# A change to a kernel

A Trainium2 kernel in Tile for eight cores. Each change is traced through the code before it is run; then its result is given, and at the end why.

## The inputs

From the reference program:

~~~python
D_MODEL = 1024
BATCH = 1
SEQ = 512
DEPTH = 2
N_A_LAYERS = DEPTH // 2
N_B_LAYERS = DEPTH - N_A_LAYERS
GDN_HEADS = 8
GDN_DK = 128
GDN_DV = 128
D_QK = GDN_HEADS * GDN_DK
D_VA = GDN_HEADS * GDN_DV
GDN_CONV_CH = 2 * D_QK + D_VA
GDN_IN = 2 * D_QK + 2 * D_VA + 2 * GDN_HEADS
CONV_WIDTH = 4
CHUNK = 64
MLA_HEADS = 8
Q_LORA = 512
KV_LORA = 256
D_NOPE = 128
D_ROPE = 64
D_V = 128
ROPE_THETA = 10000.0
Q_BLOCK = 128
N_EXPERTS = 64
TOP_K = 8
N_GROUPS = 8
TOPK_GROUPS = 4
D_EXPERT = 256
D_SHARED = 256
ROUTED_SCALE = 2.5
EXPERT_BLOCK = 128
DN_ALPHA = (2 * DEPTH) ** 0.25
DN_BETA = (8 * DEPTH) ** -0.25
EPS = 1e-6
LN_EPS = 1e-5
F32 = jnp.float32
kernel_name = 'yoco_gdn_mla_moe_deepnorm'
~~~

The reference program's inputs, by name, type and shape, before any split over the cores:

~~~text
x: bfloat16 [1, 512, 1024]
a_w_in: bfloat16 [1, 1024, 4112]
a_conv_w: bfloat16 [1, 4, 3072]
a_A_log: bfloat16 [1, 8]
a_dt_bias: bfloat16 [1, 8]
a_onorm_w: bfloat16 [1, 128]
a_w_out: bfloat16 [1, 1024, 1024]
b_w_dq: bfloat16 [1, 1024, 512]
b_qnorm_w: bfloat16 [1, 512]
b_w_uq: bfloat16 [1, 512, 1536]
b_w_o: bfloat16 [1, 1024, 1024]
kv_w_dkv: bfloat16 [1024, 320]
kv_norm_w: bfloat16 [256]
kv_w_ukv: bfloat16 [256, 2048]
ln1_g: bfloat16 [2, 1024]
ln1_b: bfloat16 [2, 1024]
ln2_g: bfloat16 [2, 1024]
ln2_b: bfloat16 [2, 1024]
moe_w_router: bfloat16 [2, 1024, 64]
moe_router_bias: bfloat16 [2, 64]
moe_w_gate: bfloat16 [2, 64, 1024, 256]
moe_w_up: bfloat16 [2, 64, 1024, 256]
moe_w_down: bfloat16 [2, 64, 256, 1024]
moe_ws_gate: bfloat16 [2, 1024, 256]
moe_ws_up: bfloat16 [2, 1024, 256]
moe_ws_down: bfloat16 [2, 256, 1024]
~~~

## The kernel

This version passes the check below. Parts that the changes do not touch are left out, as marked.

~~~python
import ml_dtypes
import numpy as np
from concourse import mybir
import concourse.bass as bass
from concourse.kernels.custom_comms.mesh import (
    tile_mesh_allgather_device,
    tile_mesh_alltoall_device,
)
AXES = ("core_a", "core_b", "hbm")
GROUPS = [list(range(8))]
DT = mybir.dt
BF, F16, F32 = DT.bfloat16, DT.float16, DT.float32
Alu = mybir.AluOpType
AF = mybir.ActivationFunctionType
AX = mybir.AxisListType
ALPHA = 4.0 ** 0.25
EPS = 1e-6
LN_EPS = 1e-5
NEG = -1e30
NBUF = 7
CAP = 128
MAXP = 4
def input_shard_spec():
    return {
        "a_A_log": (None, AXES),
        "a_dt_bias": (None, AXES),
        "b_w_uq": (None, None, AXES),
        "kv_w_ukv": (None, AXES),
        "moe_w_gate": (None, AXES, None, None),
        "moe_w_up": (None, AXES, None, None),
        "moe_w_down": (None, AXES, None, None),
    }
def _mask_pack():
    p = np.arange(128)
    j, i = p[:, None], p[None, :]
    m_eq = np.where(i >= j, 0.0, NEG)
    m_el = np.where(i > j, 0.0, NEG)
    m_ca = np.where(i <= j, 0.0, NEG)
    lv = []
    for l in range(7):
        b = 1 << l
        lv.append(-((j // (2 * b) == i // (2 * b)) & ((j // b) % 2 == 0) & ((i // b) % 2 == 1)).astype(np.float32))
    sel = [np.repeat((p % 8 == n)[:, None].astype(np.float32), 128, 1) for n in range(8)]
    return np.concatenate([m_eq, m_el, m_ca] + lv + sel, 1).astype(ml_dtypes.bfloat16)
def _parity_pack():
    p, r = np.arange(128)[:, None], np.arange(8)[None, :]
    return np.where(p // 64 == r % 2, 2.5, 0.0).astype(np.float32)
def _rope_pack():
    inv = 1.0 / (10000.0 ** (np.arange(0, 64, 2, dtype=np.float32) / 64))
    ang = (np.arange(512, dtype=np.float32)[:, None] * inv[None, :]).astype(np.float32)
    cos, sin = np.cos(ang).T, np.sin(ang).T
    return np.concatenate([cos, cos, -sin, sin], 0).astype(np.float32)
def kernel(tc, ins, outs):
    nc = tc.nc
    V, S, G, T, D = nc.vector, nc.scalar, nc.gpsimd, nc.tensor, nc.sync
    pid_d = nc.sync.partition_id()
    pid_v = nc.vector.partition_id()
    def bc(ap, shape):
        return ap.to_broadcast(shape)
    def wview(t):
        return t.rearrange("(k p) c -> p k c", p=128)
    with tc.sbuf_pool(name="main", bufs=1) as pool, tc.psum_pool(name="ps", bufs=4) as psum:
        uid = [0]
        SYNC = mybir.DependencyInfo(mybir.DependencyClass.Sync, mybir.DependencyReason.DATA)
        def load(out, in_, after=None, **kw):
            i = D.dma_start(out=out, in_=in_, **kw)
            if after is not None:
                tc.add_manual_dep(i.ins, after.ins.name, SYNC, reason="keep bulk loads off the exchanges")
            return i
        def sb(shape, dt, name):
            return pool.tile(shape, dt, name=name)
        one_tag = [False]
        def ps(shape=(128, 512), dt=F32, tag=None):
            uid[0] += 1
            tag = tag or ("ps" if one_tag[0] else ("ps", "pp", "pq", "pp")[uid[0] % 4])
            return psum.tile(list(shape), dt, name="ps%d" % uid[0], tag=tag, bufs=4 if tag == "pp" else 2)
        S.preload_act_table_set("natural_log_exp_and_others")
        x_tok = pool.tile([128, 4, 1024], BF, name="x_tok", tag="xa")
        w_in = wview(ins["a_w_in"][0])
# ... lines 80 to 82 left out
        wq = pool.tile([128, 8, 4, 128], BF, name="w_in_qkvz", tag="yr")
        def load_w(n):
            D.dma_start(out=wq[:, :, n, :], in_=w_in[:, :, bass.ds(pid_d * 128 + n * 1024, 128)])
        load_w(1)
        for n in range(2):
            D.dma_start(out=wab[:, :, n:n + 1], in_=w_in[:, :, bass.ds(pid_d + 4096 + 8 * n, 1)],
                        allow_slow_non_contiguous=True)
        sc2 = sb([128, 2], BF, "sc2")
        D.dma_start(out=sc2[:, 0:1], in_=ins["a_A_log"][0:1, 0:1].to_broadcast([128, 1]))
        D.dma_start(out=sc2[:, 1:2], in_=ins["a_dt_bias"][0:1, 0:1].to_broadcast([128, 1]))
        convw = sb([128, 3, 4], BF, "convw")
        cw = ins["a_conv_w"][0].rearrange("w c -> c w")
        for n in range(3):
            D.dma_start(out=convw[:, n, :], in_=cw[bass.ds(pid_d * 128 + n * 1024, 128), :],
                        allow_slow_non_contiguous=True)
        load_w(0)
        msk = sb([128, 18, 128], BF, "msk")
        D.dma_start(out=msk[:].rearrange("p a b -> p (a b)"), in_=nc.inline_tensor(_mask_pack(), name="mpack")[:, :])
        load_w(2)
        load_w(3)
        parb = sb([128, 8], F32, "parb")
        D.dma_start(out=parb[:], in_=nc.inline_tensor(_parity_pack(), name="ppack")[:, :])
# ... lines 105 to 110 left out
        w_out = pool.tile([128, 8, 1024], BF, name="w_out", tag="wo")
# ... lines 112 to 118 left out
        def load_shared(l, after=None):
            o = moe_w[l]
            o["router"] = pool.tile([128, 8, 64], BF, name="w_router%d" % l, tag="router")
            load(o["router"][:], wview(ins["moe_w_router"][l]), after)
            o["rbias"] = pool.tile([128, 64], BF, name="rbias%d" % l)
            load(o["rbias"][:], ins["moe_router_bias"][l:l + 1, :].to_broadcast([128, 64]), after)
            o["sg"] = pool.tile([128, 8, 256], BF, name="sg%d" % l, tag="sg")
            o["su"] = pool.tile([128, 8, 256], BF, name="su%d" % l, tag="su")
            o["sd"] = pool.tile([128, 2, 1024], BF, name="sd%d" % l, tag="sd")
            load(o["sg"][:], wview(ins["moe_ws_gate"][l]), after)
            load(o["su"][:], wview(ins["moe_ws_up"][l]), after)
            load(o["sd"][:], wview(ins["moe_ws_down"][l]), after)
        def load_experts(l, es, after=None):
            o = moe_w[l]
            for e in es:
                gu = pool.tile([128, 8, 512], BF, name="gu%d_%d" % (e, l), tag="wgu", bufs=NBUF)
                load(gu[:, :, 0:256], wview(ins["moe_w_gate"][l, e]), after)
                load(gu[:, :, 256:512], wview(ins["moe_w_up"][l, e]), after)
                wd = pool.tile([128, 2, 1024], BF, name="wd%d_%d" % (e, l), tag="wd", bufs=NBUF)
                load(wd[:], wview(ins["moe_w_down"][l, e]), after)
                o["gu", e] = gu
                o["d", e] = wd
# ... lines 141 to 150 left out
        V.tensor_scalar(id_bf[:], dif[:], 0.0, None, op0=Alu.is_equal)
        id_h = sb([128, 128], F16, "id_h")
        V.tensor_scalar(id_h[:], dif[:], 0.0, None, op0=Alu.is_equal)
        V.tensor_scalar(idf_t[:], dif[:], 0.0, None, op0=Alu.is_equal)
        triu_t = sb([128, 128], F32, "triu_t")
# ... lines 156 to 165 left out
        G.memset(mean_bf[:], 1.0 / 1024)
        one_bf = sb([128, 128], BF, "one_bf")
        G.memset(one_bf[:], 1.0)
        one_h = sb([128, 128], F16, "one_h")
        G.memset(one_h[:], 1.0)
# ... lines 171 to 180 left out
        xds = [nc.dram_tensor("xdram%d" % l, [640, 1024], F16) for l in range(2)]
        yds = [nc.dram_tensor("ydram%d" % l, [640, 1024], F16) for l in range(2)]
        epsc = sb([128, 4], F32, "epsc")
        G.memset(epsc[:, 0:1], EPS)
        G.memset(epsc[:, 1:2], LN_EPS)
        G.memset(epsc[:, 2:3], 1.0)
        G.memset(epsc[:, 3:4], float(np.log(128.0 ** -0.5)))
        sc2f = sb([128, 2], F32, "sc2f")
        V.tensor_copy(sc2f[:], sc2[:])
        cwf = sb([128, 3, 4], F32, "cwf")
        V.tensor_copy(cwf[:], convw[:])
        diag = sb([128, 3, 4, 128], BF, "diag")
        def zero_fill(l, after=None):
            load(xds[l][0:128, :], zer[:], after)
            for a in range(5):
                load(yds[l][a * 128:(a + 1) * 128, :], zer[:], after)
        zero_fill(0)
        stage = [tc.sbuf_pool(name="gdn", bufs=1)]
        cur = [stage[0].__enter__()]
        def sb(shape, dt, name):
            return cur[0].tile(shape, dt, name=name)
        def next_stage(nm):
            stage[0].__exit__(None, None, None)
            stage[0] = tc.sbuf_pool(name=nm, bufs=1)
            cur[0] = stage[0].__enter__()
        man = tc.manual_schedule(engines={mybir.EngineType.Activation})
        man.__enter__()
        xT = sb([128, 8, 512], BF, "xT")
        for a in range(4):
            for hh in range(2):
                p = ps([128, 4, 128], BF)
                for k in range(4):
                    T.transpose(p[:, k, :], x_tok[:, a, (hh * 4 + k) * 128:(hh * 4 + k + 1) * 128], id_bf[:])
                (V.tensor_copy if hh else S.copy)(xT[:, hh * 4:hh * 4 + 4, a * 128:(a + 1) * 128], p[:])
        hT = pool.tile([128, 8, 64], F32, name="hT_x", tag="h", bufs=2)
        V.tensor_copy(hT[:], xT[:, :, bass.ds(pid_v * 64, 64)])
        def proj(n):
            p = ps()
            for k in range(8):
                T.matmul(p[:], lhsT=wq[:, k, n, :], rhs=xT[:, k, :], start=(k == 0), stop=(k == 7))
            return conv_in(n, p)
        def conv_in(n, p):
            for w in range(4):
                V.tensor_scalar(diag[:, n, w, :], id_bf[:], cwf[:, n, w:w + 1], None, op0=Alu.mult)
            pr = cur[0].tile([128, 516], F16, name="proj%d" % n, tag="proj", bufs=2)
            G.memset(pr[:, 0:3], 0.0)
            V.tensor_copy(pr[:, 3:515], p[:])
            return pr
        def conv(n, pr):
            p2 = ps()
            for w in range(4):
                T.matmul(p2[:], lhsT=diag[:, n, w, :], rhs=pr[:, w:w + 512], start=(w == 0), stop=(w == 3))
            o = sb([128, 512], F16, "qkv%d" % n)
            S.activation(o[:], p2[:], AF.Silu)
            return o
        pr1 = proj(1)
        pab = ps([128, 4, 2])
        for c in range(4):
            for k in range(8):
                T.matmul(pab[:, c, :], lhsT=xT[:, k, c * 128:(c + 1) * 128], rhs=wab[:, k, :], start=(k == 0), stop=(k == 7))
        y = sb([128, 2, 4], F32, "y_ab")
        V.tensor_scalar(y[:, 0, :], pab[:, :, 0], sc2f[:, 1:2], None, op0=Alu.add)
        V.tensor_scalar(y[:, 1, :], pab[:, :, 1], -1.0, None, op0=Alu.mult)
        ny = sb([128, 2, 4], F32, "ny")
        ex = sb([128, 2, 4], F32, "ex")
        expA = sb([128, 1], F32, "expA")
        S.activation(expA[:], sc2f[:, 0:1], AF.Exp)
        S.activation(ny[:], y[:], AF.Abs)
        S.activation(ex[:], ny[:], AF.Exp, scale=-1.0)
        lse = sb([128, 2, 4], F32, "lse")
        S.activation(lse[:], ex[:], AF.Ln, bias=epsc[:, 2:3])
        sp = sb([128, 2, 4], F32, "sp")
        V.scalar_tensor_tensor(sp[:], y[:], 0.0, lse[:], op0=Alu.max, op1=Alu.add)
        gl = sb([128, 4], F32, "gl")
        V.tensor_scalar(gl[:], sp[:, 0, :], expA[:, 0:1], -1.0, op0=Alu.mult, op1=Alu.mult)
        pr0 = proj(0)
        pg = ps([128, 2, 4])
        T.matmul(pg[:, 0, :], lhsT=triu, rhs=gl[:], start=True, stop=True)
        T.matmul(pg[:, 1, :], lhsT=onesf, rhs=gl[:], start=True, stop=True)
# ... lines 260 to 269 left out
        V.tensor_copy(spl[:, 1, :], rem[:, 0, :])
        V.tensor_tensor(rem[:, 1, :], rem[:, 0, :], spl[:, 1, :], op=Alu.subtract)
        V.tensor_copy(spl[:, 2, :], rem[:, 1, :])
        prow3 = ps([24, 128], BF)
        T.transpose(prow3[:], spl[:].rearrange("p a b -> p (a b)"), id_bf[:])
        rows3 = sb([24, 128], BF, "rows3")
        V.tensor_copy(rows3[:], prow3[:])
        cols = sb([128, 4, 4], F32, "cols")
        CLR, CKD, CGL, CB = 0, 1, 2, 3
        V.tensor_copy(cols[:, CLR, :], rw[:, 0, :])
        V.tensor_tensor(cols[:, CKD, :], gg[:, 1, :], gg[:, 0, :], op=Alu.subtract)
        V.tensor_copy(cols[:, CGL, :], gg[:, 1, :])
        V.tensor_scalar(cols[:, CB, :], sp[:, 1, :], -1.0, None, op0=Alu.mult)
        ng = sb([128, 4], F32, "ng")
        V.tensor_scalar(ng[:], gg[:, 0, :], -1.0, None, op0=Alu.mult)
        pEL, pEQ, pRQ = ps(), ps(), ps()
        mbc = lambda n: bc(msk_bf[:, n:n + 1, :], [128, 4, 128])
        T.matmul(pEL[:], lhsT=id_bf[:], rhs=mbc(1), start=True, stop=False)
        for c in range(4):
            cs = slice(c * 128, (c + 1) * 128)
            T.matmul(pEL[:, cs], lhsT=sel8[0:24, c, :], rhs=rows3[:], start=False, stop=(c == 3))
        T.matmul(pEQ[:], lhsT=id_bf[:], rhs=mbc(0), start=True, stop=False)
        for c in range(4):
            cs = slice(c * 128, (c + 1) * 128)
            T.matmul(pEQ[:, cs], lhsT=sel8[0:24, 4 + c, :], rhs=rows3[:], start=False, stop=(c == 3))
        for c in range(4):
            cs = slice(c * 128, (c + 1) * 128)
            T.matmul(pRQ[:, cs], lhsT=sel8[0:24, 4 + c, :], rhs=rows3[:], start=True, stop=True)
        S.preload_act_table_set("silu_and_others")
        kT = conv(1, pr1)
        sqk = cur[0].tile([128, 512], BF, name="sqk", tag="sq")
        V.tensor_tensor(sqk[:], kT[:], kT[:], op=Alu.mult)
        pnk = ps()
        T.matmul(pnk[:], lhsT=one_bf[:], rhs=sqk[:], start=True, stop=True)
        qT = conv(0, pr0)
        sqq = cur[0].tile([128, 512], BF, name="sqq", tag="sq")
        V.tensor_tensor(sqq[:], qT[:], qT[:], op=Alu.mult)
        pnq = ps()
        T.matmul(pnq[:], lhsT=one_bf[:], rhs=sqq[:], start=True, stop=True)
        S.preload_act_table_set("natural_log_exp_and_others")
        rn = cur[0].tile([128, 2, 512], F32, name="rn")
        rn16 = sb([128, 2, 512], F16, "rn16")
        S.activation(rn[:, 0, :], pnk[:], AF.Ln, bias=epsc[:, 0:1])
        S.activation(rn16[:, 0, :], rn[:, 0, :], AF.Exp, scale=-0.5)
        ecol = sb([128, 4, 4], F32, "ecol")
        S.activation(ecol[:], cols[:], AF.Exp)
        EL = sb([128, 512], F16, "EL")
        EQ = sb([128, 512], F16, "EQ")
        RQ = sb([128, 512], F16, "RQ")
        for c in range(4):
            cs = slice(c * 128, (c + 1) * 128)
            S.activation(EL[:, cs], pEL[:, cs], AF.Exp, bias=ng[:, c:c + 1])
        kn = sb([128, 512], F16, "kn")
        V.tensor_tensor(kn[:], kT[:], rn16[:, 0, :], op=Alu.mult)
        S.activation(rn[:, 1, :], pnq[:], AF.Ln, bias=epsc[:, 0:1])
        S.activation(rn16[:, 1, :], rn[:, 1, :], AF.Exp, scale=-0.5, bias=epsc[:, 3:4])
        pKK = ps()
        for c in range(4):
            cs = slice(c * 128, (c + 1) * 128)
            T.matmul(pKK[:, cs], lhsT=kn[:, cs], rhs=kn[:, cs], start=True, stop=True)
        LT = sb([128, 4, 128], F16, "LT")
        V.tensor_tensor(LT[:].rearrange("p a b -> p (a b)"), pKK[:], EL[:], op=Alu.mult)
        for c in range(4):
            cs = slice(c * 128, (c + 1) * 128)
            S.activation(EQ[:, cs], pEQ[:, cs], AF.Exp, bias=ng[:, c:c + 1])
        S.activation(RQ[:], pRQ[:], AF.Exp)
        ltall = pool.tile([128, 7, 4, 128], F16, name="ltall", tag="xa")
        lts = []
        def level_mask(l, eng):
            t = ltall[:, l]
            eng.tensor_tensor(t, LT[:], bc(lvm[:, l:l + 1, :], [128, 4, 128]), op=Alu.mult)
            lts.append(t)
        level_mask(0, V)
        level_mask(1, V)
        for l in range(2, 7):
            level_mask(l, G)
        one_tag[0] = True
        halves = (slice(0, 2), slice(2, 4))
        pA = [ps([128, 2, 128], tag="pp") for _ in halves]
        pT_ = [ps([128, 2, 128], tag="pp") for _ in halves]
        A, Tm = [None, None], [None, None]
        def snap(dst, src, l, q, nm, eng):
            t = cur[0].tile([128, 2, 128], F16, name="%s_%d_%d" % (nm, l, q), tag="%s%d" % (nm, q), bufs=2)
            (S.copy if eng is S else eng.tensor_copy)(t[:], src[:])
            dst[q] = t
        for q, h_ in enumerate(halves):
            id2 = bc(id_h[:].unsqueeze(1), [128, 2, 128])
            T.matmul(pT_[q][:], lhsT=id_h[:], rhs=id2, start=True, stop=False)
            T.matmul(pA[q][:], lhsT=id_h[:], rhs=id2, start=True, stop=False)
            for i in range(2):
                T.matmul(pT_[q][:, i, :], lhsT=lts[0][:, q * 2 + i, :], rhs=id_h[:], start=False, stop=(i == 1))
            T.matmul(pA[q][:], lhsT=id_h[:], rhs=lts[0][:, h_, :], start=False, stop=True)
            snap(Tm, pT_[q], 0, q, "Tm", S)
            snap(A, pA[q], 0, q, "Am", V)
        def fill(l):
            if l in (1, 2):
                for k in range(4 * l - 4, 4 * l):
                    T.matmul(hold("vp")[:], lhsT=wq[:, k, 2, :], rhs=xT[:, k, :], start=(k == 0), stop=(k == 7))
                if l == 2:
                    vp.append(conv_in(2, hold("vp")))
            elif l == 3:
                vp.append(conv(2, vp[0]))
            elif l in (4, 5):
                for c in range(2 * l - 8, 2 * l - 6):
                    for k in range(8):
                        T.matmul(hold("z", [128, 4, 128])[:, c, :], lhsT=xT[:, k, c * 128:(c + 1) * 128], rhs=wq[:, k, 3, :],
                                 start=(k == 0), stop=(k == 7))
        def side_work(l):
            if l == 1:
                V.tensor_tensor(qn_[:], qT[:], rn16[:, 1, :], op=Alu.mult)
                G.tensor_tensor(qg[:], qn_[:], RQ[:], op=Alu.mult)
                for c in range(4):
                    cs = slice(c * 128, (c + 1) * 128)
                    T.transpose(hold("k", [128, 4, 128], F16)[:, c, :], kn[:, cs], id_h[:])
            elif l == 2:
                V.tensor_tensor(kw[:], hold("k")[:], eb(CLR), op=Alu.mult)
                S.preload_act_table_set("silu_and_others")
            elif l == 3:
                V.tensor_tensor(kd[:], hold("k")[:], eb(CKD), op=Alu.mult)
            elif l == 4:
                for c in range(4):
                    cs = slice(c * 128, (c + 1) * 128)
                    T.transpose(hold("v", [128, 4, 128], F16)[:, c, :], vp[1][:, cs], id_h[:])
            elif l == 5:
                V.tensor_tensor(vb[:], hold("v")[:], eb(CB), op=Alu.mult)
                S.activation(zs[:], hold("z")[:], AF.Silu)
                S.preload_act_table_set("natural_log_exp_and_others")
                G.tensor_tensor(zs[:], zs[:], bc(onorm[:].unsqueeze(1), [128, 4, 128]), op=Alu.mult)
            elif l == 6:
                for c in range(4):
                    cs = slice(c * 128, (c + 1) * 128)
                    T.matmul(hold("kq")[:, cs], lhsT=kn[:, cs], rhs=qn_[:, cs], start=True, stop=True)
                V.tensor_tensor(attnT[:], hold("kq")[:], EQ[:], op=Alu.mult)
        vp = []
        zs = sb([128, 4, 128], F32, "zs")
        held = {}
        def hold(nm, shape=(128, 512), dt=F32):
            if nm not in held:
                held[nm] = ps(shape, dt, tag="pq")
            return held[nm]
        qn_ = sb([128, 512], F16, "qn_")
        qg = sb([128, 512], F16, "qg")
        kw = pool.tile([128, 4, 128], F16, name="kw", tag="hhi", bufs=2)
        kd = pool.tile([128, 4, 128], F16, name="kd", tag="hhi", bufs=2)
        vb = pool.tile([128, 4, 128], F16, name="vb", tag="hlo", bufs=2)
        attnT = pool.tile([128, 512], F16, name="attnT", tag="hlo", bufs=2)
        eb = lambda n: bc(ecol[:, n, :].unsqueeze(2), [128, 4, 128])
        for l in range(1, 7):
            M1 = [None, None]
            for q in range(2):
                pm = ps([128, 2, 128], tag="ps")
                for i in range(2):
                    T.matmul(pm[:, i, :], lhsT=lts[l][:, q * 2 + i, :], rhs=Tm[q][:, i, :], start=True, stop=True)
                snap(M1, pm, l, q, "M1", S if q and l not in (3,) else V)
            fill(l)
            for q in range(2):
                if l < 6:
                    for i in range(2):
                        T.matmul(pT_[q][:, i, :], lhsT=A[q][:, i, :], rhs=M1[q][:, i, :], start=False, stop=True,
                                 skip_group_check=True)
                for i in range(2):
                    T.matmul(pA[q][:, i, :], lhsT=M1[q][:, i, :], rhs=A[q][:, i, :], start=False, stop=True,
                             skip_group_check=True)
                if l < 6:
                    snap(Tm, pT_[q], l, q, "Tm", S if l != 2 else V)
                snap(A, pA[q], l, q, "Am", V if (q == 0 or l < 6) else S)
            side_work(l)
        one_tag[0] = False
        plr = ps([128, 70], BF)
        T.transpose(plr[:], lnrow[:], id_bf[0:70, 0:70])
        lnpq = pool.tile([128, 70], F32, name="lnpq")
        V.tensor_copy(lnpq[:], plr[:])
        lnp = lnpq[:, 0:64].rearrange("p (n l k) -> p n l k", n=4, l=2)
        qn = lnpq[:, 64:70]
        pu = ps([128, 4, 128])
        pw = ps([128, 4, 128])
        Ac = [A[c // 2][:, c % 2, :] for c in range(4)]
        for c in range(4):
            T.matmul(pu[:, c, :], lhsT=Ac[c], rhs=vb[:, c, :], start=True, stop=True)
            T.matmul(pw[:, c, :], lhsT=kw[:, c, :], rhs=Ac[c], start=True, stop=True)
        wT = sb([128, 4, 128], F16, "wT")
        S.copy(wT[:], pw[:])
        u = rn[:, 0, :].rearrange("p (a b) -> p a b", a=4)
        V.tensor_copy(u[:, 0, :], pu[:, 0, :])
        V.tensor_copy(u[:, 1:4, :], pu[:, 1:4, :])
        ogT = pool.tile([128, 512], F16, name="ogT", tag="oT")
        S32 = S16 = None
# ... lines 457 to 459 left out
        sq_j = sb([128, 128], F32, "sq_junk")
        for c in range(4):
            cs = slice(c * 128, (c + 1) * 128)
            vn = cur[0].tile([128, 128], F16, name="vn%d" % c, tag="vn", bufs=2)
            if c == 0:
                V.tensor_copy(vn[:], u[:, c, :])
            else:
                pws = ps([128, 128])
                T.matmul(pws[:], lhsT=wT[:, c, :], rhs=S16[:], start=True, stop=True)
                V.tensor_tensor(vn[:], u[:, c, :], pws[:], op=Alu.subtract)
            if c < 3:
                pS = ps([128, 128])
                T.matmul(pS[:], lhsT=kd[:, c, :], rhs=vn[:], start=True, stop=True)
            po = ps([128, 128])
            if c > 0:
                T.matmul(po[:], lhsT=qg[:, cs], rhs=S16[:], start=True, stop=False)
            T.matmul(po[:], lhsT=attnT[:, cs], rhs=vn[:], start=(c == 0), stop=True)
            if c < 3:
                S16n = cur[0].tile([128, 128], F16, name="S16_%d" % c, tag="S16_", bufs=2)
                S32n = cur[0].tile([128, 128], F32, name="S32_%d" % c, tag="S32_", bufs=2)
                if c == 0:
                    V.tensor_copy(S16n[:], pS[:])
                    V.tensor_copy(S32n[:], pS[:])
                else:
                    V.scalar_tensor_tensor(S16n[:], S32[:], ecol[:, CGL, c:c + 1], pS[:], op0=Alu.mult, op1=Alu.add)
                    V.scalar_tensor_tensor(S32n[:], S32[:], ecol[:, CGL, c:c + 1], pS[:], op0=Alu.mult, op1=Alu.add)
                S16, S32 = S16n, S32n
            S.activation(sq_j[:], po[:], AF.Square, accum_out=ssq[:, c:c + 1])
            S.activation(rstd[:, c:c + 1], ssq[:, c:c + 1], AF.Ln, scale=1.0 / 128, bias=epsc[:, 0:1])
            S.activation(rstd[:, c:c + 1], rstd[:, c:c + 1], AF.Exp, scale=-0.5)
            V.scalar_tensor_tensor(og[:, c, :], po[:], rstd[:, c:c + 1], zs[:, c, :], op0=Alu.mult, op1=Alu.mult)
            pT = ps([128, 128], F16)
            T.transpose(pT[:], og[:, c, :], id_h[:])
            S.copy(ogT[:, cs], pT[:])
        def exchange_heads(oT, nm):
            rec = pool.tile([128, 8, 64], F16, name="rec_" + nm, tag="rec")
            tile_mesh_alltoall_device(tc, rec[:], oT[:].rearrange("p (s t) -> p s t", s=8), "R p S t -> S p R t",
                                      replica_groups=GROUPS)
            return rec
        def out_proj(rec, w):
            p = ps([128, 8, 64])
            got = None
            for d in range(8):
                for h in range(8):
                    i_ = T.matmul(p[:, d, :], lhsT=w[:, h, d * 128:(d + 1) * 128], rhs=rec[:, h, :],
                                  start=(h == 0), stop=(h == 7))
                    got = got or i_
            return p, got
        def layer_norm(h_prev, p, which, l, nm):
            y32 = sb([128, 8, 64], F32, "y32" + nm)
            y16 = pool.tile([128, 8, 64], F16, name="y16" + nm, tag="oT")
            ysq = sb([128, 8, 64], BF, "ysq" + nm)
            st = ps([128, 2, 64])
            for q in range(2):
                hs = slice(q * 4, q * 4 + 4)
                V.scalar_tensor_tensor(y32[:, hs, :], h_prev[:, hs, :], ALPHA, p[:, hs, :], op0=Alu.mult, op1=Alu.add)
                V.tensor_copy(y16[:, hs, :], y32[:, hs, :])
# ... lines 517 to 528 left out
            rs = sb([128, 64], F32, "rs" + nm)
            S.activation(rs[:], var[:], AF.Ln, bias=epsc[:, 1:2])
            S.activation(rs[:], rs[:], AF.Exp, scale=-0.5)
            h = pool.tile([128, 8, 64], F32, name="h" + nm, tag="h", bufs=2)
            hi = pool.tile([128, 8, 64], F16, name="hhi" + nm, tag="hhi", bufs=2)
            lo = pool.tile([128, 8, 64], F16, name="hlo" + nm, tag="hlo", bufs=2)
            for q in range(2):
                hs = slice(q * 4, q * 4 + 4)
                V.tensor_tensor(y32[:, hs, :], y32[:, hs, :], bc(rs[:].unsqueeze(1), [128, 4, 64]), op=Alu.mult)
                for d in range(q * 4, q * 4 + 4):
                    g_, b_ = lnp[:, 2 * which, l, d:d + 1], lnp[:, 2 * which + 1, l, d:d + 1]
                    if d % 2 == 0:
                        S.activation(h[:, d, :], y32[:, d, :], AF.Identity, scale=g_, bias=b_)
                    else:
                        V.tensor_scalar(h[:, d, :], y32[:, d, :], g_, b_, op0=Alu.mult, op1=Alu.add)
                V.tensor_copy(hi[:, hs, :], h[:, hs, :])
                V.tensor_tensor(lo[:, hs, :], h[:, hs, :], hi[:, hs, :], op=Alu.subtract)
            return h, hi, lo
        def moe(l, h, hi, lo):
            W = moe_w[l]
# ... lines 549 to 551 left out
            for d in range(8):
                T.transpose(pxs[:, d, :], hi[:, d, :], id_h[:])
            xs = sb([64, 1024], F16, "xs" + nm)
            V.tensor_copy(xs[:, 0:512], pxs[:, 0:4, :].rearrange("p a b -> p (a b)"))
# ... lines 556 to 566 left out
            sc = sb([128, 64], F32, "sc" + nm)
            S.activation(sc[:], pl[:], AF.Exp, scale=-1.0)
            S.preload_act_table_set("silu_and_others")
            V.tensor_scalar(sc[:], sc[:], 1.0, None, op0=Alu.add)
            V.reciprocal(sc[:], sc[:])
# ... lines 572 to 599 left out
            for m in range(4):
                w = W["sg"] if m < 2 else W["su"]
                for d in range(8):
                    T.matmul(pgu[:, m, :], lhsT=w[:, d, (m % 2) * 128:(m % 2 + 1) * 128], rhs=hi[:, d, :],
# ... lines 604 to 631 left out
            def gather(pm, e_pm, e, px, ix, ws_, tgc, suffix):
                P = cur[0].tile([128, 4, 128], F16, name="P%s%s" % (suffix, nm), tag="P", bufs=2)
                for c in range(4):
                    V.tensor_scalar(P[:, c, :], iota1[:], pm[:, c, e_pm], None, op0=Alu.is_equal)
                for c in range(4):
                    T.matmul(px, lhsT=P[:, c, :], rhs=tgc(c), start=(c == 0), stop=(c == 3))
                V.tensor_scalar(ix, px[:, 0:1], prow[:, 0:1], None, op0=Alu.max)
                V.tensor_copy(ws_, px[:, 1:2])
                xg = cur[0].tile([128, 1024], F16, name="xg%s%s" % (suffix, nm), tag="xg", bufs=3)
                G.indirect_dma_start(out=xg[:], out_offset=None, in_=xdram[:, :],
                                     in_offset=bass.IndirectOffsetOnAxis(ap=ix, axis=0))
                return xg
            def st_in(xg, suffix):
                pxt = ps([128, 8, 128], F16)
                for d in range(8):
                    got_x.append(T.transpose(pxt[:, d, :], xg[:, d * 128:(d + 1) * 128], id_h[:]))
                xt = cur[0].tile([128, 8, 128], F16, name="xt%s%s" % (suffix, nm), tag="xt", bufs=2)
                V.tensor_copy(xt[:, 0:4, :], pxt[:, 0:4, :])
                S.copy(xt[:, 4:8, :], pxt[:, 4:8, :])
                return xt
            def st_gu(xt, gu, ws_, suffix):
                p = ps()
                for d in range(8):
                    T.matmul(p[:], lhsT=xt[:, d, :], rhs=gu[:, d, :], start=(d == 0), stop=(d == 7))
                sl = cur[0].tile([128, 256], F32, name="sl%s%s" % (suffix, nm), tag="sl", bufs=2)
                S.activation(sl[:], p[:, 0:256], AF.Silu)
                hu = cur[0].tile([128, 256], F16, name="hu%s%s" % (suffix, nm), tag="hu", bufs=2)
                V.scalar_tensor_tensor(hu[:], sl[:], ws_, p[:, 256:512], op0=Alu.mult, op1=Alu.mult)
                return hu
            def st_t(hu, suffix):
                p = ps([128, 2, 128], F16)
                for m in range(2):
                    T.transpose(p[:, m, :], hu[:, m * 128:(m + 1) * 128], id_h[:])
                ht = cur[0].tile([128, 2, 128], F16, name="ht%s%s" % (suffix, nm), tag="ht", bufs=2)
                V.tensor_copy(ht[:], p[:])
                return ht
            def st_dn(ht, wd, ix, suffix):
                Y = cur[0].tile([128, 1024], F16, name="Y%s%s" % (suffix, nm), tag="Y", bufs=2)
                for hh in range(2):
                    p = ps()
                    for m in range(2):
                        T.matmul(p[:], lhsT=ht[:, m, :], rhs=wd[:, m, hh * 512:(hh + 1) * 512],
                                 start=(m == 0), stop=(m == 1))
                    (S.copy if hh else V.tensor_copy)(Y[:, hh * 512:(hh + 1) * 512], p[:])
                G.indirect_dma_start(out=ydram[:, :], out_offset=bass.IndirectOffsetOnAxis(ap=ix, axis=0),
                                     in_=Y[:], in_offset=None, compute_op=Alu.add)
            Xg = [gather(posm, slice(e, e + 1), e, pix[:, e, :], idx[:, e:e + 1], wsl[:, e:e + 1],
                         lambda c, e=e: tg[:, c, e, :], "%d" % e) for e in range(3)]
            def more(e):
                Xg.append(gather(posm, slice(e, e + 1), e, pix[:, e, :], idx[:, e:e + 1], wsl[:, e:e + 1],
                                 lambda c, e=e: tg[:, c, e, :], "%d" % e))
            xt = {0: st_in(Xg[0], "0")}
            if l == 0:
                load_experts(0, range(6, 8), got_x[0])
                w_dqkv = pool.tile([128, 8, 832], BF, name="w_dqkv", tag="wo")
# ... lines 687 to 715 left out
            with tc.If(most > 0):
                for e in range(8):
                    n_e = nc.values_load(npi[0:1, e:e + 1], min_val=0, max_val=MAXP - 1)
                    with tc.For_i(0, n_e, 1):
# ... lines 720 to 723 left out
                        idxf = cur[0].tile([128, 1], DT.int32, name="idx%s%s" % (sfx, nm), tag="idxf")
                        wsf = cur[0].tile([128, 1], F32, name="wsl%s%s" % (sfx, nm), tag="wslf")
# ... lines 726 to 729 left out
            yrec = pool.tile([64, 8, 1024], F16, name="yrec" + nm, tag="xa")
# ... lines 731 to 739 left out
        def ln_after_moe(l, h, hi, lo, nm):
            res, pr, first = moe(l, h, hi, lo)
            return layer_norm(res, pr, 1, l, nm) + (first,)
# ... lines 743 to 800 left out
        lall = pool.tile([128, 8, 13, 64], F16, name="lall", tag="xa")
        tile_mesh_allgather_device(tc, lall[:], lat[:], "R p k t -> S p R k t", replica_groups=GROUPS)
        pq = ps()
# ... lines 804 to 812 left out
        w_o = pool.tile([128, 8, 1024], BF, name="w_o", tag="wo")
# ... lines 814 to 856 left out
        oT = pool.tile([128, 512], F16, name="oT", tag="oT")
        SCALE = 192.0 ** -0.5
        for i in range(4):
# ... lines 860 to 871 left out
            pe = cur[0].tile([128, 512], F32, name="pe%d" % i, tag="pe", bufs=2)
# ... lines 873 to 875 left out
            pn = cur[0].tile([128, 512], F16, name="pn%d" % i, tag="pn", bufs=2)
# ... lines 877 to 880 left out
            pTs = cur[0].tile([128, 4, 128], F16, name="pTs%d" % i, tag="pTs", bufs=2)
# ... lines 882 to 892 left out
        of = pool.tile([64, 1024], BF, name="of", tag="h", bufs=2)
# ... lines 894 to 898 left out
        oall = pool.tile([64, 8, 1024], BF, name="oall", tag="xa")
# ... lines 900 to 906 left out
~~~

## The check

Each version is built for the chip and then run in the instruction-level simulator with its race detector on. The run must end, and the outputs must be finite and agree with the reference within bounds. A version can fail by a data race, a semaphore race, a deadlock, NaN or inf, wrong values, a read of memory that it has not written, or a refusal by the build. The simulator fills memory that was never written with NaN and refuses most reads of bytes that still belong to an earlier tile. Tile gives a tile its slot at its first write; tiles of one tag take their slots in the order in which the code first writes them, while other ready work may be reordered; a deadlock over slots is found when the kernel is built.

## Change 1, to the kernel above

~~~diff
--- before.py
+++ after.py
@@ -83,13 +83,13 @@
         wq = pool.tile([128, 8, 4, 128], BF, name="w_in_qkvz", tag="yr")
         def load_w(n):
             D.dma_start(out=wq[:, :, n, :], in_=w_in[:, :, bass.ds(pid_d * 128 + n * 1024, 128)])
-        load_w(1)
         for n in range(2):
             D.dma_start(out=wab[:, :, n:n + 1], in_=w_in[:, :, bass.ds(pid_d + 4096 + 8 * n, 1)],
                         allow_slow_non_contiguous=True)
         sc2 = sb([128, 2], BF, "sc2")
         D.dma_start(out=sc2[:, 0:1], in_=ins["a_A_log"][0:1, 0:1].to_broadcast([128, 1]))
         D.dma_start(out=sc2[:, 1:2], in_=ins["a_dt_bias"][0:1, 0:1].to_broadcast([128, 1]))
+        load_w(1)
         convw = sb([128, 3, 4], BF, "convw")
         cw = ins["a_conv_w"][0].rearrange("w c -> c w")
         for n in range(3):
@@ -186,9 +186,7 @@
         G.memset(epsc[:, 2:3], 1.0)
         G.memset(epsc[:, 3:4], float(np.log(128.0 ** -0.5)))
         sc2f = sb([128, 2], F32, "sc2f")
-        V.tensor_copy(sc2f[:], sc2[:])
         cwf = sb([128, 3, 4], F32, "cwf")
-        V.tensor_copy(cwf[:], convw[:])
         diag = sb([128, 3, 4, 128], BF, "diag")
         def zero_fill(l, after=None):
             load(xds[l][0:128, :], zer[:], after)
@@ -203,7 +201,7 @@
             stage[0].__exit__(None, None, None)
             stage[0] = tc.sbuf_pool(name=nm, bufs=1)
             cur[0] = stage[0].__enter__()
-        man = tc.manual_schedule(engines={mybir.EngineType.Activation})
+        man = tc.manual_schedule(engines={mybir.EngineType.Activation, mybir.EngineType.PE})
         man.__enter__()
         xT = sb([128, 8, 512], BF, "xT")
         for a in range(4):
@@ -214,11 +212,9 @@
                 (V.tensor_copy if hh else S.copy)(xT[:, hh * 4:hh * 4 + 4, a * 128:(a + 1) * 128], p[:])
         hT = pool.tile([128, 8, 64], F32, name="hT_x", tag="h", bufs=2)
         V.tensor_copy(hT[:], xT[:, :, bass.ds(pid_v * 64, 64)])
-        def proj(n):
-            p = ps()
-            for k in range(8):
+        def proj_mm(n, p, ks):
+            for k in ks:
                 T.matmul(p[:], lhsT=wq[:, k, n, :], rhs=xT[:, k, :], start=(k == 0), stop=(k == 7))
-            return conv_in(n, p)
         def conv_in(n, p):
             for w in range(4):
                 V.tensor_scalar(diag[:, n, w, :], id_bf[:], cwf[:, n, w:w + 1], None, op0=Alu.mult)
@@ -226,18 +222,20 @@
             G.memset(pr[:, 0:3], 0.0)
             V.tensor_copy(pr[:, 3:515], p[:])
             return pr
-        def conv(n, pr):
-            p2 = ps()
+        def conv(n, pr, tag=None):
+            p2 = ps(tag=tag)
             for w in range(4):
                 T.matmul(p2[:], lhsT=diag[:, n, w, :], rhs=pr[:, w:w + 512], start=(w == 0), stop=(w == 3))
+            return p2
+        def act_silu(n, p2):
             o = sb([128, 512], F16, "qkv%d" % n)
             S.activation(o[:], p2[:], AF.Silu)
             return o
-        pr1 = proj(1)
         pab = ps([128, 4, 2])
         for c in range(4):
             for k in range(8):
                 T.matmul(pab[:, c, :], lhsT=xT[:, k, c * 128:(c + 1) * 128], rhs=wab[:, k, :], start=(k == 0), stop=(k == 7))
+        V.tensor_copy(sc2f[:], sc2[:])
         y = sb([128, 2, 4], F32, "y_ab")
         V.tensor_scalar(y[:, 0, :], pab[:, :, 0], sc2f[:, 1:2], None, op0=Alu.add)
         V.tensor_scalar(y[:, 1, :], pab[:, :, 1], -1.0, None, op0=Alu.mult)
@@ -253,7 +251,13 @@
         V.scalar_tensor_tensor(sp[:], y[:], 0.0, lse[:], op0=Alu.max, op1=Alu.add)
         gl = sb([128, 4], F32, "gl")
         V.tensor_scalar(gl[:], sp[:, 0, :], expA[:, 0:1], -1.0, op0=Alu.mult, op1=Alu.mult)
-        pr0 = proj(0)
+        S.preload_act_table_set("silu_and_others")
+        pk_ = ps()
+        proj_mm(1, pk_, range(8))
+        V.tensor_copy(cwf[:], convw[:])
+        pr1 = conv_in(1, pk_)
+        pq_ = ps()
+        proj_mm(0, pq_, range(4))
         pg = ps([128, 2, 4])
         T.matmul(pg[:, 0, :], lhsT=triu, rhs=gl[:], start=True, stop=True)
         T.matmul(pg[:, 1, :], lhsT=onesf, rhs=gl[:], start=True, stop=True)
@@ -270,6 +274,13 @@
         V.tensor_copy(spl[:, 1, :], rem[:, 0, :])
         V.tensor_tensor(rem[:, 1, :], rem[:, 0, :], spl[:, 1, :], op=Alu.subtract)
         V.tensor_copy(spl[:, 2, :], rem[:, 1, :])
+        proj_mm(0, pq_, range(4, 8))
+        pkc = conv(1, pr1)
+        kT = act_silu(1, pkc)
+        S.preload_act_table_set("natural_log_exp_and_others")
+        sqk = cur[0].tile([128, 512], BF, name="sqk", tag="sq")
+        V.tensor_tensor(sqk[:], kT[:], kT[:], op=Alu.mult)
+        pr0 = conv_in(0, pq_)
         prow3 = ps([24, 128], BF)
         T.transpose(prow3[:], spl[:].rearrange("p a b -> p (a b)"), id_bf[:])
         rows3 = sb([24, 128], BF, "rows3")
@@ -282,6 +293,10 @@
         V.tensor_scalar(cols[:, CB, :], sp[:, 1, :], -1.0, None, op0=Alu.mult)
         ng = sb([128, 4], F32, "ng")
         V.tensor_scalar(ng[:], gg[:, 0, :], -1.0, None, op0=Alu.mult)
+        pnk = ps()
+        T.matmul(pnk[:], lhsT=one_bf[:], rhs=sqk[:], start=True, stop=True)
+        pv_ = ps()
+        proj_mm(2, pv_, range(0, 4))
         pEL, pEQ, pRQ = ps(), ps(), ps()
         mbc = lambda n: bc(msk_bf[:, n:n + 1, :], [128, 4, 128])
         T.matmul(pEL[:], lhsT=id_bf[:], rhs=mbc(1), start=True, stop=False)
@@ -295,18 +310,6 @@
         for c in range(4):
             cs = slice(c * 128, (c + 1) * 128)
             T.matmul(pRQ[:, cs], lhsT=sel8[0:24, 4 + c, :], rhs=rows3[:], start=True, stop=True)
-        S.preload_act_table_set("silu_and_others")
-        kT = conv(1, pr1)
-        sqk = cur[0].tile([128, 512], BF, name="sqk", tag="sq")
-        V.tensor_tensor(sqk[:], kT[:], kT[:], op=Alu.mult)
-        pnk = ps()
-        T.matmul(pnk[:], lhsT=one_bf[:], rhs=sqk[:], start=True, stop=True)
-        qT = conv(0, pr0)
-        sqq = cur[0].tile([128, 512], BF, name="sqq", tag="sq")
-        V.tensor_tensor(sqq[:], qT[:], qT[:], op=Alu.mult)
-        pnq = ps()
-        T.matmul(pnq[:], lhsT=one_bf[:], rhs=sqq[:], start=True, stop=True)
-        S.preload_act_table_set("natural_log_exp_and_others")
         rn = cur[0].tile([128, 2, 512], F32, name="rn")
         rn16 = sb([128, 2, 512], F16, "rn16")
         S.activation(rn[:, 0, :], pnk[:], AF.Ln, bias=epsc[:, 0:1])
@@ -321,8 +324,6 @@
             S.activation(EL[:, cs], pEL[:, cs], AF.Exp, bias=ng[:, c:c + 1])
         kn = sb([128, 512], F16, "kn")
         V.tensor_tensor(kn[:], kT[:], rn16[:, 0, :], op=Alu.mult)
-        S.activation(rn[:, 1, :], pnq[:], AF.Ln, bias=epsc[:, 0:1])
-        S.activation(rn16[:, 1, :], rn[:, 1, :], AF.Exp, scale=-0.5, bias=epsc[:, 3:4])
         pKK = ps()
         for c in range(4):
             cs = slice(c * 128, (c + 1) * 128)
@@ -333,6 +334,9 @@
             cs = slice(c * 128, (c + 1) * 128)
             S.activation(EQ[:, cs], pEQ[:, cs], AF.Exp, bias=ng[:, c:c + 1])
         S.activation(RQ[:], pRQ[:], AF.Exp)
+        proj_mm(2, pv_, range(4, 8))
+        pqc = conv(0, pr0, tag="pq")
+        pr2 = conv_in(2, pv_)
         ltall = pool.tile([128, 7, 4, 128], F16, name="ltall", tag="xa")
         lts = []
         def level_mask(l, eng):
@@ -362,45 +366,50 @@
             snap(Tm, pT_[q], 0, q, "Tm", S)
             snap(A, pA[q], 0, q, "Am", V)
         def fill(l):
-            if l in (1, 2):
-                for k in range(4 * l - 4, 4 * l):
-                    T.matmul(hold("vp")[:], lhsT=wq[:, k, 2, :], rhs=xT[:, k, :], start=(k == 0), stop=(k == 7))
-                if l == 2:
-                    vp.append(conv_in(2, hold("vp")))
-            elif l == 3:
-                vp.append(conv(2, vp[0]))
-            elif l in (4, 5):
-                for c in range(2 * l - 8, 2 * l - 6):
+            if l == 2:
+                held["vc"] = conv(2, pr2, tag="pq")
+            elif l == 1:
+                for c in range(4):
+                    cs = slice(c * 128, (c + 1) * 128)
+                    T.transpose(hold("k", [128, 4, 128], F16)[:, c, :], kn[:, cs], id_h[:])
+            elif l in (3, 4):
+                for c in range(2 * l - 6, 2 * l - 4):
                     for k in range(8):
                         T.matmul(hold("z", [128, 4, 128])[:, c, :], lhsT=xT[:, k, c * 128:(c + 1) * 128], rhs=wq[:, k, 3, :],
                                  start=(k == 0), stop=(k == 7))
+                if l == 4:
+                    T.matmul(hold("nq")[:], lhsT=one_bf[:], rhs=sqq[:], start=True, stop=True)
+            elif l == 5:
+                for c in range(4):
+                    cs = slice(c * 128, (c + 1) * 128)
+                    T.transpose(hold("v", [128, 4, 128], F16)[:, c, :], vT[0][:, cs], id_h[:])
         def side_work(l):
             if l == 1:
-                V.tensor_tensor(qn_[:], qT[:], rn16[:, 1, :], op=Alu.mult)
-                G.tensor_tensor(qg[:], qn_[:], RQ[:], op=Alu.mult)
-                for c in range(4):
-                    cs = slice(c * 128, (c + 1) * 128)
-                    T.transpose(hold("k", [128, 4, 128], F16)[:, c, :], kn[:, cs], id_h[:])
+                S.preload_act_table_set("silu_and_others")
+                qT.append(act_silu(0, pqc))
+                V.tensor_tensor(kw[:], hold("k")[:], eb(CLR), op=Alu.mult)
             elif l == 2:
-                V.tensor_tensor(kw[:], hold("k")[:], eb(CLR), op=Alu.mult)
-                S.preload_act_table_set("silu_and_others")
+                vT.append(act_silu(2, held["vc"]))
+                V.tensor_tensor(kd[:], hold("k")[:], eb(CKD), op=Alu.mult)
             elif l == 3:
-                V.tensor_tensor(kd[:], hold("k")[:], eb(CKD), op=Alu.mult)
+                V.tensor_tensor(sqq[:], qT[0][:], qT[0][:], op=Alu.mult)
             elif l == 4:
-                for c in range(4):
-                    cs = slice(c * 128, (c + 1) * 128)
-                    T.transpose(hold("v", [128, 4, 128], F16)[:, c, :], vp[1][:, cs], id_h[:])
-            elif l == 5:
-                V.tensor_tensor(vb[:], hold("v")[:], eb(CB), op=Alu.mult)
                 S.activation(zs[:], hold("z")[:], AF.Silu)
                 S.preload_act_table_set("natural_log_exp_and_others")
+                S.activation(rn[:, 1, :], hold("nq")[:], AF.Ln, bias=epsc[:, 0:1])
+                S.activation(rn16[:, 1, :], rn[:, 1, :], AF.Exp, scale=-0.5, bias=epsc[:, 3:4])
                 G.tensor_tensor(zs[:], zs[:], bc(onorm[:].unsqueeze(1), [128, 4, 128]), op=Alu.mult)
+            elif l == 5:
+                V.tensor_tensor(qn_[:], qT[0][:], rn16[:, 1, :], op=Alu.mult)
+                G.tensor_tensor(qg[:], qn_[:], RQ[:], op=Alu.mult)
+                V.tensor_tensor(vb[:], hold("v")[:], eb(CB), op=Alu.mult)
             elif l == 6:
                 for c in range(4):
                     cs = slice(c * 128, (c + 1) * 128)
                     T.matmul(hold("kq")[:, cs], lhsT=kn[:, cs], rhs=qn_[:, cs], start=True, stop=True)
                 V.tensor_tensor(attnT[:], hold("kq")[:], EQ[:], op=Alu.mult)
-        vp = []
+        sqq = cur[0].tile([128, 512], BF, name="sqq", tag="sq")
+        qT, vT = [], []
         zs = sb([128, 4, 128], F32, "zs")
         held = {}
         def hold(nm, shape=(128, 512), dt=F32):
@@ -420,7 +429,7 @@
                 pm = ps([128, 2, 128], tag="ps")
                 for i in range(2):
                     T.matmul(pm[:, i, :], lhsT=lts[l][:, q * 2 + i, :], rhs=Tm[q][:, i, :], start=True, stop=True)
-                snap(M1, pm, l, q, "M1", S if q and l not in (3,) else V)
+                snap(M1, pm, l, q, "M1", S if q and l not in (2, 3) else V)
             fill(l)
             for q in range(2):
                 if l < 6:
@@ -431,7 +440,7 @@
                     T.matmul(pA[q][:, i, :], lhsT=M1[q][:, i, :], rhs=A[q][:, i, :], start=False, stop=True,
                              skip_group_check=True)
                 if l < 6:
-                    snap(Tm, pT_[q], l, q, "Tm", S if l != 2 else V)
+                    snap(Tm, pT_[q], l, q, "Tm", S if l not in (2, 3) else V)
                 snap(A, pA[q], l, q, "Am", V if (q == 0 or l < 6) else S)
             side_work(l)
         one_tag[0] = False
@@ -450,7 +459,8 @@
         wT = sb([128, 4, 128], F16, "wT")
         S.copy(wT[:], pw[:])
         u = rn[:, 0, :].rearrange("p (a b) -> p a b", a=4)
-        V.tensor_copy(u[:, 0, :], pu[:, 0, :])
+        vn0 = cur[0].tile([128, 128], F16, name="vn0", tag="vn", bufs=2)
+        V.tensor_copy(vn0[:], pu[:, 0, :])
         V.tensor_copy(u[:, 1:4, :], pu[:, 1:4, :])
         ogT = pool.tile([128, 512], F16, name="ogT", tag="oT")
         S32 = S16 = None
@@ -460,10 +470,8 @@
         sq_j = sb([128, 128], F32, "sq_junk")
         for c in range(4):
             cs = slice(c * 128, (c + 1) * 128)
-            vn = cur[0].tile([128, 128], F16, name="vn%d" % c, tag="vn", bufs=2)
-            if c == 0:
-                V.tensor_copy(vn[:], u[:, c, :])
-            else:
+            vn = vn0 if c == 0 else cur[0].tile([128, 128], F16, name="vn%d" % c, tag="vn", bufs=2)
+            if c > 0:
                 pws = ps([128, 128])
                 T.matmul(pws[:], lhsT=wT[:, c, :], rhs=S16[:], start=True, stop=True)
                 V.tensor_tensor(vn[:], u[:, c, :], pws[:], op=Alu.subtract)
~~~

### Trace

1. Inventory, in diff order.
 - Load of `wq` slice 1 moves behind `wab` and `sc2`.
 - `sc2f` and `cwf` copies move later.
 - `manual_schedule` now also covers PE, so PE keeps written order.
 - `proj` splits into `proj_mm` (k ranges) plus `conv_in`; `conv` splits into `conv` (PSUM, optional tag) plus `act_silu`.
 - `pab` comes before `pk_`; a silu preload follows `gl`; `pq_` is accumulated in two halves around `pg`.
 - Conv and silu of k move up; `pnk` and half of `pv_` go before `pEL`.
 - The q norm moves into the loop (`hold("nq")`, `sqq`, `rn[:, 1, :]`, `rn16[:, 1, :]`).
 - `fill` and `side_work` are rewritten over tag `pq`; `qT` and `vT` become lists.
 - Two `snap` engine choices change; `vn0` is written straight from `pu`.

2. Does any moved copy leave a reader first? `V.tensor_copy(sc2f[:], sc2[:])` stands before `y` and `expA`, its first printed readers. `V.tensor_copy(cwf[:], convw[:])` stands before `conv_in(1, pk_)`, the first user of `cwf`. `load_w(1)` still precedes the matmuls on `wq[:, k, 1, :]`, and Tile draws that edge. The bytes are produced under the same names.

3. PSUM tags. `ps` picks `("ps","pp","pq","pp")[uid % 4]`, with two, four and two banks. The eight `xT` tiles leave the phase unchanged. Taking no `ps` call in left-out lines before them or in 260-269, the order is: 9 `pab` pp, 10 `pk_` pq, 11 `pq_` pp, 12 `pg` ps, 13 `pkc` pp, 14 `prow3` pq, 15 `pnk` pp, 16 `pv_` ps, 17 `pEL` pp, 18 `pEQ` pq, 19 `pRQ` pp, 20 `pKK` ps, 21 `pqc` pq (explicit).

4. With PE in written order, can a tile wait for a slot freed only by later PE work?
 - pp: 9, 11, 13 and 15 take the banks of `xT` tiles 1, 3, 5, 7. `pEL` needs `pab`, read by the two `y` operations. `pRQ` needs `pq_`, whose second half and `conv_in(0, pq_)` stand earlier.
 - ps: `pg` and `pv_` take tiles 4 and 8. `pKK` needs `pg`, read for the printed `gg` uses well before; those exact reads are in lines left out.
 - pq: `pk_` and `prow3` take 2 and 6. `pEQ` needs `pk_`, read by `conv_in(1, pk_)`; `pqc` needs `prow3`, read by `rows3`.
 Every release stands before its claimant.

5. The long-lived `pv_` is the sharper case: it is open from `range(0, 4)` to `range(4, 8)`. Only `pKK` claims a ps bank between, and it takes the other one. The first loop `pm` needs the `pv_` bank, read by `pr2 = conv_in(2, pv_)`. That writes a third `proj` tile in two slots, so it needs `pr1` free; its reader `conv(1, pr1)` is already issued before `prow3`. The chain ends.

6. Accumulation across the gaps: `pq_` and `pv_` start at k=0 and stop at k=7, with other groups between. The Trainium skill's PSUM page says a first matmul clears written bits over its own bank and quadrants only. Each `[128, 512]` fp32 tile is 2048 bytes, one whole bank, so `pg`, `pEL` or `pKK` cannot clear these groups.

7. Entering the inversion, first writes on pp are `pT_[0]`, `pA[0]`, `pT_[1]`, `pA[1]`, needing `pkc`, `pnk`, `pEL`, `pRQ`. Their readers are `act_silu(1, pkc)`, the Ln, the EL exps and `S.activation(RQ[:], pRQ[:], AF.Exp)`, all before the ACT `snap`s in manual order. No cycle forms.

8. The `pq` ring by hand through the loop; the banks held are `pEQ` and `pqc`.
 - l=1: `k` takes `pEQ`, read by the EQ exps before. `side_work(1)` issues `act_silu(0, pqc)` and reads `k` for `kw`.
 - l=2: `vc` takes `pqc`, freed by that silu; `side_work(2)` reads `vc` and reads `k` for `kd`.
 - l=3: `z` takes `k`, both readers past; c = 0, 1.
 - l=4: c = 2, 3, then `nq` takes `vc`, freed by silu of v.
 - l=5: `v` takes `z`, read by `S.activation(zs[:], hold("z")[:], AF.Silu)` in l=4.
 - l=6: `kq` takes `nq`, read by the Ln in l=4.
 Six claims, each behind its release, and `pm` turns over on ps through its own snaps.

9. Do values exist when read? `sqq` is written in `side_work(3)` from `qT[0]`, appended in l=1, and used by `nq` in l=4. Tag `sq` has one slot; `sqk` is last read by the `pnk` matmul, far earlier. `rn16[:, 1, :]` is written in l=4 and read for `qn_` in l=5; `kq` reads `qn_` in l=6. `vT[0]` is appended in l=2 and read in l=5. `held` and the lists are bound before the first call of `fill(1)`. `kw` before `kd` and `vb` before `attnT` keep the `hhi` and `hlo` order.

10. Activation tables. ACT order: Exp, Abs, Exp, Ln; silu load; silu of k; log-exp load; Ln and Exps through RQ; copies; silu load in l=1; silu of q and v, then z in l=4; log-exp load; Ln and Exp for q. Every printed Silu follows a silu load, and every printed Exp or Ln a log-exp load. Lines 260-269 now sit under the silu set; whether an activation stands there is not visible. The ScalarE page says a compiler pass places a load before each activation that needs one.

11. `vn0` is a VectorE read of PSUM into fp16 SBUF, legal for that engine. `u[:, 0, :]` is no longer written, and the only printed reader was the removed `c == 0` branch; `u[:, c, :]` is read for c = 1..3, filled by the `u[:, 1:4, :]` copy. `vn2` reuses the slot of `vn0` after the c=0 matmuls. The tile overlays `rn[:, 0, :]`, whose earlier reader is the Exp into `rn16[:, 0, :]`; Tile orders that write.

12. Downstream phase: does the tag rotation shift for the rest? Before, calls 9 to 25 end with `pA` and `pT_`, then 12 `pm`, five holds (`vp`, `k`, `z`, `v`, `kq`) and one `conv(2)`: 43. After, also 25, then 12 `pm`, holds `k`, `z`, `nq`, `v`, `kq`, and `vc`: 43. `plr` is call 44 either way, so later tags are identical.

13. PE in written order after the loop: `pu` 45 pp needs `pT_[0]`, last snapped in l=5. `pw` 46 pq needs `v`, read by `vb`. For c=0, `pS` takes the `pT_[1]` bank, last snapped in l=5, `po` a `pm` bank, and the transpose waits for `og`, fed by the same c. Where manual scheduling ends is not printed, so MoE and attention under PE order cannot be fully traced; the printed `gather`, `st_in`, `st_gu` bodies consume each tile after producing it.

14. Weighing: no printed line leaves a read unfed, a bank shared or a slot cycle. The riskiest new claim is the two-bank `pq` ring under fixed PE order. It is closed at its tightest points by `qT.append(act_silu(0, pqc))` in l=1 and the `zs` silu in l=4. The remaining doubt is PE order in unseen code. The forecast is that this version passes.

Verdict before the run: it passes the check (chance of passing: 86 in 100).

### Result

The version passed the check.

## Why change 1 passed

A near version deadlocked:

~~~text
concourse.bass_interp.DeadlockException: Deadlock detected!
Tile ps23_473 (needed by I-486, InstMatmult from kernel.py::362) is waiting for a slot of tag 'pp' of pool 'ps' (bufs=4); all of that tag's slots are held by ps21_452, ps22_472, ps24_474, ps25_475.
If the tiles on a line above must be live at the same time, raise bufs= for their tag or give some of them another tag.
Core 0, ins I-487, InstMatmult from kernel.py::364 deadlocked waiting for instruction I-486, InstMatmult from kernel.py::362 to start in instruction I-487
Core 0, ins I-488, InstMatmult from kernel.py::364 deadlocked waiting for instruction I-487, InstMatmult from kernel.py::364 to start in instruction I-488
[cut]
~~~

From that version to this one:

~~~diff
--- before.py
+++ after.py
@@ -336,5 +336,5 @@
         S.activation(RQ[:], pRQ[:], AF.Exp)
         proj_mm(2, pv_, range(4, 8))
-        pqc = conv(0, pr0)
+        pqc = conv(0, pr0, tag="pq")
         pr2 = conv_in(2, pv_)
         ltall = pool.tile([128, 7, 4, 128], F16, name="ltall", tag="xa")
@@ -367,7 +367,7 @@
             snap(A, pA[q], 0, q, "Am", V)
         def fill(l):
-            if l == 1:
+            if l == 2:
                 held["vc"] = conv(2, pr2, tag="pq")
-            elif l == 2:
+            elif l == 1:
                 for c in range(4):
                     cs = slice(c * 128, (c + 1) * 128)
@@ -387,11 +387,11 @@
             if l == 1:
                 S.preload_act_table_set("silu_and_others")
+                qT.append(act_silu(0, pqc))
+                V.tensor_tensor(kw[:], hold("k")[:], eb(CLR), op=Alu.mult)
             elif l == 2:
-                qT.append(act_silu(0, pqc))
                 vT.append(act_silu(2, held["vc"]))
-                V.tensor_tensor(kw[:], hold("k")[:], eb(CLR), op=Alu.mult)
+                V.tensor_tensor(kd[:], hold("k")[:], eb(CKD), op=Alu.mult)
             elif l == 3:
                 V.tensor_tensor(sqq[:], qT[0][:], qT[0][:], op=Alu.mult)
-                V.tensor_tensor(kd[:], hold("k")[:], eb(CKD), op=Alu.mult)
             elif l == 4:
                 S.activation(zs[:], hold("z")[:], AF.Silu)
~~~

The tightest place is the PSUM tile `pqc`, claimed just before the inversion and read only inside its loop. The inversion needs four long-lived banks of tag `pp`: `pT_[0]`, `pA[0]`, `pT_[1]`, `pA[1]`, in that order of first write. The tag has four slots, so every earlier `pp` tile must be read out first.

`pqc = conv(0, pr0, tag="pq")` keeps `pqc` out of that set. The near version wrote `pqc = conv(0, pr0)`. As call 21 it took `pp`, since 21 % 4 is 1. The message agrees: ps21, ps22, ps24 and ps25 hold the slots, which are `pqc`, `pA[0]`, `pT_[0]` and `pT_[1]`, and ps23, `pA[1]`, waits.

The only reader of `pqc` was `qT.append(act_silu(0, pqc))` in `side_work(2)`. ACT issues it after `snap(Tm, pT_[q], 0, q, "Tm", S)`, whose q=1 trip needs PE matmuls standing behind the blocked one. Both engines are under `manual_schedule`, so neither can step past.

Now the silu stands in `side_work(1)`, and the two `pq` banks turn over through the loop. The deciding rule, seen in the code and the message: a tile holds its slot until its readers are done, and where `manual_schedule` keeps both queues in written order, a claimant must not stand ahead, on its queue, of work that the readers of all the tiles holding its tag's slots wait for.

On a chip. No chip run of this version is shown, and a pass in the simulator leaves that open.

The trace in hindsight. The forecast was right. Steps 3, 7 and 8 decided it together: call 21 moved to `pq`, four `pp` banks released before the inversion, six `pq` claims each behind its release. The recounts agree: calls 9 to 25 before the loop, 43 after it, `plr` as 44.



Step 3 assumed no `ps` call in left-out lines; the message's ps21 to ps25 match that count. Step 4 (`gg` readers), step 10 (lines 260-269) and step 13 (later phases) rested on unseen lines. The pass settles them for this check. Steps 5 and 13 also guessed which freed bank goes to the first `pm` and to `pS`.

To carry over. When PE joins a manually ordered ACT, list for each PSUM tag the tiles still unread as a group of long-lived tiles claims its slots, and check that each reader is issued ahead of the claim on both queues. A tile read only inside the loop, on a manually ordered engine behind that group's work, must not share a tag whose slots that group fills completely.
